# A change to a kernel

A Trainium2 kernel in Tile. Each change is traced through the code before it is run; then its result is given, and at the end why.

## The inputs

From the reference program:

~~~python
D_MODEL = 1024
BATCH = 1
SEQ = 1024
DEPTH = 2
DEC_BATCH = 8
DEC_SEQ = 8
PAST_LEN = 8192
PAGE_SIZE = 128
GLA_HEADS = 4
GLA_DK = D_MODEL // 2
GLA_DV = D_MODEL
GLA_DK_HEAD = GLA_DK // GLA_HEADS
GLA_DV_HEAD = GLA_DV // GLA_HEADS
GATE_RANK = 16
GATE_TAU = 16.0
GLA_CHUNK = 64
WINDOWS = (128, 512, 2048)
DILATIONS = (1, 4, 16)
N_GROUPS = 3
HEAD_DIM = 64
HEADS_PER_GROUP = D_MODEL // HEAD_DIM
KV_HEADS = 4
Q_PER_KV = HEADS_PER_GROUP // KV_HEADS
Q_BLOCK = 128
N_BUCKETS = 32
MAX_EXACT = 16
MAX_DISTANCE = 2048
D_FF = -(-8 * D_MODEL // (3 * 256)) * 256
EPS = 1e-6
kernel_name = 'yoco_gla_dilated_swa_decode_step'
_drawn_inputs = setup_inputs
def setup_inputs(seed: int = 0) -> dict:
    key = jax.random.key(seed)
    ks = jax.random.split(key, 20)
    n_a = DEPTH // 2
    n_b = DEPTH - n_a
    f32 = jnp.float32
    nrm = lambda k, shp, sc: jax.random.normal(k, shp, f32) * sc
    x_prompt = nrm(ks[0], (BATCH, SEQ, D_MODEL), 1.0)
    x_sample = nrm(ks[1], (DEC_BATCH, DEC_SEQ, D_MODEL), 1.0)
    state_gla = nrm(ks[2], (n_a, DEC_BATCH, GLA_HEADS, GLA_DK_HEAD, GLA_DV_HEAD), 0.5)
    cache_win1 = nrm(ks[3], (DEC_BATCH, min(WINDOWS[0], PAST_LEN), 2, KV_HEADS, HEAD_DIM), 1.0)
    cache_win2 = nrm(ks[4], (DEC_BATCH, min(WINDOWS[1], PAST_LEN), 2, KV_HEADS, HEAD_DIM), 1.0)
    cache_win3 = nrm(ks[5], (DEC_BATCH, min(WINDOWS[2], PAST_LEN), 2, KV_HEADS, HEAD_DIM), 1.0)
    norm_g = 1.0 + nrm(ks[6], (DEPTH, 4, D_MODEL), 0.02)
    w_in_a = nrm(ks[7], (n_a, D_MODEL, 2 * GLA_DK + 2 * GLA_DV + GATE_RANK), D_MODEL ** -0.5)
    w_a2 = nrm(ks[8], (n_a, GATE_RANK, GLA_DK), GATE_RANK ** -0.5)
    b_a = nrm(ks[9], (n_a, GLA_DK), 0.1)
    g_onorm = 1.0 + nrm(ks[10], (n_a, GLA_DV_HEAD), 0.02)
    w_o_a = nrm(ks[11], (n_a, GLA_DV, D_MODEL), GLA_DV ** -0.5)
    g_kv = 1.0 + nrm(ks[12], (D_MODEL,), 0.02)
    w_kv = nrm(ks[13], (D_MODEL, N_GROUPS * 2 * KV_HEADS * HEAD_DIM), D_MODEL ** -0.5)
    w_q_b = nrm(ks[14], (n_b, D_MODEL, N_GROUPS * HEADS_PER_GROUP * HEAD_DIM), D_MODEL ** -0.5)
    w_o_b = nrm(ks[15], (n_b, HEADS_PER_GROUP * HEAD_DIM, D_MODEL), (HEADS_PER_GROUP * HEAD_DIM) ** -0.5)
    rel_bias = nrm(ks[16], (N_BUCKETS, N_GROUPS * HEADS_PER_GROUP), 0.1)
    w_gate_up = nrm(ks[17], (DEPTH, D_MODEL, 2 * D_FF), D_MODEL ** -0.5)
    w_down = nrm(ks[18], (DEPTH, D_FF, D_MODEL), D_FF ** -0.5)
    return {'x_prompt': x_prompt, 'x_sample': x_sample, 'state_gla': state_gla,
            'cache_win1': cache_win1, 'cache_win2': cache_win2, 'cache_win3': cache_win3,
            'norm_g': norm_g, 'w_in_a': w_in_a, 'w_a2': w_a2, 'b_a': b_a, 'g_onorm': g_onorm,
            'w_o_a': w_o_a, 'g_kv': g_kv, 'w_kv': w_kv, 'w_q_b': w_q_b, 'w_o_b': w_o_b,
            'rel_bias': rel_bias, 'w_gate_up': w_gate_up, 'w_down': w_down}
def setup_inputs(seed=0):
    import zlib
    import numpy as np
    out = dict(_drawn_inputs(seed))
    spreads = {}
    factors = {'g_kv': 2.885}
    for name, (base, spread) in spreads.items():
        noise = np.random.default_rng([zlib.crc32(name.encode()), seed]).standard_normal(out[name].shape)
        drawn = base * np.exp(spread * noise) if base else spread * noise
        out[name] = __import__('jax').numpy.asarray(drawn.astype(out[name].dtype))
    for name, factor in factors.items():
        out[name] = (out[name] * factor).astype(out[name].dtype)
    return out
~~~

## The kernel

This version passes the check below. Parts that the changes do not touch are left out, as marked.

~~~python
from contextlib import ExitStack
import concourse.bass as bass
import concourse.tile as tile
from concourse import mybir
from concourse._compat import with_exitstack
F32 = mybir.dt.float32
F32R = mybir.dt.float32r
U8 = mybir.dt.uint8
AF = mybir.ActivationFunctionType
ALU = mybir.AluOpType
P = 128
D = 1024
KD = 8
SEQ = 1024
NB = 8
NS = 8
TOK = SEQ + NB * NS
EPS = 1e-6
CH = [(0, 384), (384, 384), (768, 320)]
TT = [[0, 128, 256], [0, 128, 256], [0, 128, 192]]
DFF = 2816
NHC = DFF // P
QSCALE = 128 ** -0.5
LEVELS = [64, 32, 16, 8, 4, 2, 1]
DIL = [1, 4, 16]
# ... lines 26 to 31 stand in the diff
        self.k, self.ahead = k, ahead
        self.plan, self.made, self.at = [], [], 0
    def add(self, src, shape, gain=None, cols=None):
        self.plan.append((src, shape, gain, cols))
        return len(self.plan) - 1
    def _make(self):
        k, nc = self.k, self.k.nc
        src, (a, b), gain, cols = self.plan[len(self.made)]
        n = len(self.made)
        st = k.base.tile([P, D], F32, name=f"ws{n}", tag="ws", bufs=k.nws)
        h = k.base.tile([P, D], F32R, name=f"wh{n}", tag="wh", bufs=k.nw)
        l = k.base.tile([P, D], F32R, name=f"wl{n}", tag="wl", bufs=k.nw)
        v = [t.rearrange("p (a b) -> p a b", b=b) for t in (st, h, l)]
        w = b if cols is None else cols
        with k.tc.high_priority():
            load = nc.sync.dma_start(out=v[0][:, :, :w], in_=src)
            if k.shifts and any(k.u_u[l][3] <= n < k.u_d[l][NHC - 4] for l in range(2)):
                with k.tc.issue_after(load.ins):
                    nc.sync.dma_start(out=k.shifts[0][0], in_=k.shifts[0][1])
                k.shifts.pop(0)
            if cols is not None:
# ... lines 53 to 55 left out
            if gain is None:
# ... lines 57 to 65 left out
        self.made.append((v[1], v[2]))
    def get(self, n):
        while len(self.made) <= min(n + self.ahead, len(self.plan) - 1):
            self._make()
        return self.made[n]
class Kern:
    def __init__(self, ctx, tc, ins, outs, dbg):
        self.ctx, self.tc, self.nc = ctx, tc, tc.nc
# ... lines 74 to 79 stand in the diff
        return f"{s}_{self.n}"
    def ps(self, tag):
        if tag == "mm" and self.three:
            self.turn = (self.turn + 1) % 3
            tag = "mx" if self.turn == 2 else "mm"
        if tag in ("pp", "po"):
            self.turn += 1
            tag = {"pp": "nrm", "po": "mx"}[tag] if self.turn % 2 or not self.free else "mm"
        return self.psum.tile([P, 512], F32, name=self.nm(tag), tag=tag, bufs={"mm": 2, "mx": 1, "aux": 4, "nrm": 1}[tag])
    def U(self, c):
        n = CH[c][1]
        t = "U" if n == 384 else "U2"
        return self.base.tile([P, n], F32R, name=self.nm("u"), tag=t, bufs=32 if n == 384 else 16)
    def Y(self, c, full=False):
        n = 384 if full else CH[c][1]
        t = "Y" if n == 384 else "Y2"
        return self.pool.tile([P, n], F32, name=self.nm("y"), tag=t, bufs=self.bufs[t])
    def T(self, dt=F32):
        return self.pool.tile([P, 384], dt, name=self.nm("t"), tag="T", bufs=self.bufs["T"])
    def H(self, dt=F32):
        return self.pool.tile([P, 384], dt, name=self.nm("h"), tag="H", bufs=self.bufs["H"])
    def small(self, w=4):
        return self.base.tile([P, 8], F32, name=self.nm("s"), tag="small", bufs=12)[:, :w]
# ... lines 103 to 115 stand in the diff
        nt = CH[c][1]
        w = self.W.get(unit)
        for k in range(KD):
            self.mm3(ps[:, :nt], (w[0][:, k, n0:n0 + n], w[1][:, k, n0:n0 + n]),
                     (u[k][c][0][:, :nt], u[k][c][1][:, :nt]), k == 0, k == KD - 1)
    def squares(self, sqs, src, n, k, own=None):
        nc = self.nc
        t = own or self.T()
        nc.scalar.activation(t[:, :n], src, AF.Square)
        if k % 2:
            nc.vector.tensor_add(sqs[-1][:, :n], sqs[-1][:, :n], t[:, :n])
        else:
            sqs.append(t)
    def rstd_col(self, acc, c, width, p):
        nc = self.nc
        accs = acc if isinstance(acc, list) else [acc]
        for x, a in enumerate(accs):
            for j, t0 in enumerate(TT[c]):
                nc.tensor.matmul(p[:, 384 + j:385 + j], lhsT=a[:, t0:t0 + P], rhs=self.ones,
# ... lines 135 to 139 left out
    def rstd(self, acc, c, width):
        p = self.ps("nrm")
        r = self.rstd_col(acc, c, width, p)
        for j, t0 in enumerate(TT[c]):
            self.nc.tensor.transpose(p[:, t0:t0 + P], r[:, j:j + 1].to_broadcast([P, P]), self.ident)
        return p
    def split_u(self, src, c):
        nc, n = self.nc, CH[c][1]
        h, l = self.U(c), self.U(c)
        nc.scalar.activation(h, src[:, :n], AF.Copy)
        nc.vector.tensor_sub(l, src[:, :n], h.bitcast(F32))
        return h, l
    def prenorm(self, u, hs, acc, c, g):
        nc, n = self.nc, CH[c][1]
        rb = self.rstd(acc, c, D)
        for k in range(KD):
            t = self.T()
            if g is None:
                nc.vector.tensor_mul(t[:, :n], hs[k][:, :n], rb[:, :n])
            else:
                nc.vector.scalar_tensor_tensor(
                    out=t[:, :n], in0=hs[k][:, :n], scalar=self.gain(g, k), in1=rb[:, :n],
# ... lines 162 to 165 left out
    def residual(self, c):
        hs = []
# ... lines 168 to 186 left out
    def setup(self):
        nc, tc, ctx = self.nc, self.tc, self.ctx
        self.base = ctx.enter_context(tc.tile_pool(name="base", bufs=1))
        self.psum = ctx.enter_context(tc.tile_pool(name="psum", bufs=1, space=bass.MemoryType.PSUM))
        b = self.base
        self.ident = b.tile([P, P], F32, name="ident")
# ... lines 193 to 218 left out
        def col(src, n0, n=P):
            return W.add(src[:, n0:n0 + n].rearrange("(k p) n -> p k n", p=P), (KD, P), cols=None if n == P else n)
        def col4(src, k0, n0, gain=None):
            return W.add(src[k0 * P:(k0 + 4) * P, n0:n0 + 256].rearrange("(k p) n -> p k n", p=P), (4, 256), gain)
        def col2(src, k0, n0, gain=None):
            return W.add(src[k0 * P:(k0 + 2) * P, n0:n0 + 512].rearrange("(k p) n -> p k n", p=P), (2, 512), gain)
        def row(src, k):
# ... lines 226 to 244 left out
    def ffn_units(self, l, col, row):
# ... lines 246 to 249 left out
        for m in range(NHC // 2):
# ... lines 251 to 253 left out
            for c in (2 * m, 2 * m + 1):
                self.u_d[l][c] = row(dn, c)
    def params(self):
        nc = self.nc
        for x in range(2):
            lm = self.H()
            nc.scalar.dma_start(out=lm, in_=self.i["c_lmask"][:, x * 384:(x + 1) * 384])
            nc.vector.tensor_copy(self.lmask[:, 3 * x:3 * x + 3].rearrange("p l i -> p (l i)"), lm)
        st = self.H()
        nc.scalar.dma_start(out=st[0:64, :P], in_=self.i["norm_g"].rearrange("l f (k p) -> (l f k) p", p=P))
        nc.scalar.dma_start(out=st[64:72, :P], in_=self.i["g_kv"].rearrange("(k p) -> k p", p=P))
        nc.scalar.dma_start(out=st[72:76, :P], in_=self.i["b_a"].rearrange("o (k p) -> (o k) p", p=P))
        nc.scalar.dma_start(out=st[76:78, :P], in_=self.i["g_onorm"].rearrange("o (k p) -> (o k) p", p=P))
        self.wa2 = [self.H(), self.H()]
# ... lines 268 to 270 left out
        pt = self.ps("aux")
        nc.tensor.transpose(pt[:, :78], st[0:78, :P], self.ident[0:78, 0:78])
        nc.scalar.activation(self.gains, pt[:, :78], AF.Copy)
    def bias_rows(self):
        nc = self.nc
        rb = self.H()
        nc.scalar.dma_start(out=rb[0:32, :48], in_=self.i["rel_bias"])
        nc.vector.memset(rb[32:33, :48], NEG)
        for x in range(6):
            g = x % 3
            oh = self.H()
# ... lines 282 to 284 left out
            t = self.H()
            nc.scalar.activation(t[0:16], pb[0:16, :384], AF.Copy)
            nc.scalar.dma_start(out=self.ext[x], in_=t[0:16])
    def cache_shifts(self):
        res = []
        for g, parts in ((2, 8), (1, 2), (0, 1)):
            n = (WIN[g] - NS) // parts
            for b in range(NB):
                to = self.o[7 + g][b].rearrange("w k c d -> w (k c d)")
                src = self.i[f"cache_win{g + 1}"][b].rearrange("w k c d -> w (k c d)")
# ... lines 295 to 322 stand in the diff
            else:
                nc.scalar.activation(h[:, :n], pt[:, :n], AF.Copy)
            self.squares(acc, pt[:, :n], n, k)
            nc.sync.dma_start(out=self.hT[c][k], in_=h[:, :n])
            hs.append(h)
        return hs, acc
    def evac(self, ps, c, scale=None):
        nc, n = self.nc, CH[c][1]
        t = self.Y(c)
        with self.tc.high_priority():
            nc.scalar.activation(t[:, :n], ps[:, :n], AF.Copy, scale=1.0 if scale is None else scale)
        return t
    def proj_v(self, u, h, c):
        nc, n = self.nc, CH[c][1]
        vs = [self.Y(c, full=True) for _ in range(2)]
        wv = [self.W.get(x) for x in self.u_v[h]]
        for j, t0 in enumerate(TT[c]):
            ps = self.ps("mm")
            for k in range(KD):
                w = wv[k // 4]
                self.mm3(ps[:, :256], (u[k][c][0][:, t0:t0 + P], u[k][c][1][:, t0:t0 + P]),
# ... lines 344 to 348 left out
    def gates(self, h, c):
        nc, n = self.nc, CH[c][1]
# ... lines 351 to 355 left out
        nc.scalar.activation(t[:, :n], pz[:, :n], AF.Abs, bias=ba)
        nc.vector.tensor_scalar(m[:, :n], pz[:, :n], ba, 0.0, ALU.add, ALU.min)
        nc.scalar.activation(t[:, :n], t[:, :n], AF.Exp, scale=-1.0)
        nc.scalar.activation(t[:, :n], t[:, :n], AF.Ln, bias=1.0)
# ... lines 360 to 365 left out
    def gla(self, h, c, q, k, b, vs, S):
        nc, n = self.nc, CH[c][1]
        sample = c == 2
        npr = 256 if sample else 384
        nt = npr // P
        mm = nc.tensor.matmul
# ... lines 372 to 386 left out
        for li, s in enumerate(LEVELS):
# ... lines 388 to 391 left out
            fv, bv, qv, kv = vw(f), vw(b), vw(q), vw(k)
# ... lines 393 to 412 left out
        qt, kt = self.H(), self.H()
# ... lines 414 to 416 left out
        last = b[:, :npr].rearrange("p (j i) -> p j i", i=P)[:, :, P - 1:P]
# ... lines 418 to 429 left out
        for j, t0 in enumerate(TT[c]):
# ... lines 431 to 434 left out
        ch = [[], []]
        for j in range(nt):
# ... lines 437 to 451 left out
            S = Sn
        if sample:
            nc.sync.dma_start(out=self.o[2][0, 0, h], in_=S)
            for bb in range(NB):
                Sb = self.H()
                nc.scalar.dma_start(out=Sb[:, :256], in_=self.i["state_gla"][0, bb, h])
                for f in range(2):
                    self.mmc(ch[f], po[f][:, s0 + bb * NS:s0 + (bb + 1) * NS], lhsT=Sb[:, f * P:(f + 1) * P],
# ... lines 460 to 463 left out
                for f in range(2):
                    mm(pS[:, f * P:(f + 1) * P], lhsT=km[64:128, :P], rhs=vs[f][64:128, 256:384], start=True, stop=True)
# ... lines 466 to 468 left out
            for f in range(2):
                self.mmc(ch[f], po[f][:, s0:s1], lhsT=vs[f][64:128, 256:384], rhs=att[64:128, s0:s1], start=False, stop=True)
        acc = self.T()
        nc.scalar.activation(acc[:, :n], po[0][:, :n], AF.Square)
        t = self.T()
        nc.scalar.activation(t[:, :n], po[1][:, :n], AF.Square)
        nc.vector.tensor_add(acc[:, :n], acc[:, :n], t[:, :n])
        rp = self.rstd(acc, c, 256)
# ... lines 477 to 483 left out
        return S
    def proj_a(self, u, c):
        n = CH[c][1]
        ps = self.ps("mm")
        self.gemm(ps, self.u_a, u, c, 0)
        self.nc.scalar.activation(self.aT[32 * c:32 * c + 16, :n], ps[0:16, :n], AF.Copy)
    def proj_qkv(self, u, h, c):
        ps = self.ps("mm")
        self.gemm(ps, self.u_q[h], u, c, 0)
        q = self.evac(ps, c, QSCALE)
        ps = self.ps("mm")
# ... lines 495 to 497 left out
    def proj_r(self, u, c):
        for m in range(8):
            ps = self.ps("mm")
            self.gemm(ps, self.u_r[m], u, c, 0)
            t = self.evac(ps, c)
# ... lines 503 to 514 stand in the diff
        S = None
        for s, (h, c) in enumerate(steps):
            q, k, vs = made[s]
            if s == 11:
                self.first = self.out_prep(0, 0)
            b = self.gates(h, c)
            S = self.gla(h, c, q, k, b, vs, S if c else None)
            if s + 3 < len(steps):
                made.append(self.proj_qkv(u, *steps[s + 3]))
# ... lines 524 to 528 left out
    def out_prep(self, l, c):
        nc, n = self.nc, CH[c][1]
        u = [[None] * 3 for _ in range(KD)]
        for k in range(KD):
            if l == 0:
                t = self.T()
            else:
                if k % 2 == 0:
                    x = self.wslot("wl" if k % 4 else "wh")
# ... lines 538 to 546 left out
    def out_gemm(self, l, u, c):
        nc, n = self.nc, CH[c][1]
        ys, acc = [], self.H()
        for m in range(8):
            ps = self.ps("mm")
            self.gemm(ps, self.u_o[l][m], u, c, 0)
            y = self.evac(ps, c)
            t = self.T() if m else acc
            nc.scalar.activation(t[:, :n], y[:, :n], AF.Square)
            if m:
                nc.vector.tensor_add(acc[:, :n], acc[:, :n], t[:, :n])
            ys.append(y)
        return ys, acc
    def out_norm(self, ys, acc, u2, c, g_post, g_pre, rows):
        nc = self.nc
        hs = self.residual(c)
        acc = self.postnorm(ys, acc, c, g_post, hs, not rows)
        self.prenorm(u2, hs, acc, c, g_pre)
        if rows:
            for j, t0 in enumerate(TT[c]):
                for k0 in range(0, KD, 3):
                    w = min(3, KD - k0) * P
                    pt = self.ps("nrm")
# ... lines 570 to 607 left out
        ws = [self.W.get(self.u_d[l][2 * p + e]) for e in range(2)]
        for m in range(8):
            ps = self.ps("mm")
# ... lines 611 to 654 left out
    def finish_norm(self, c, ys, g_post, u2, g_pre):
        nc, n = self.nc, CH[c][1]
        acc = []
        for k in range(KD):
            self.squares(acc, ys[k][:, :n], n, k)
        hs = self.residual(c)
        acc = self.postnorm(ys, acc, c, g_post, hs, True)
        self.prenorm(u2, hs, acc, c, g_pre)
    def kv_group(self, u, g, cs):
        nc = self.nc
        for c in cs:
            for j, t0 in enumerate(TT[c]):
                smp = c == 2 and j == 2
                ps = self.ps("mm")
                for k in range(KD):
                    w = self.W.get(self.u_kv[g][k // 2])
                    self.mm3(ps, (u[k][c][0][:, t0:t0 + P], u[k][c][1][:, t0:t0 + P]),
                             (w[0][:, k % 2], w[1][:, k % 2]), k == 0, k == KD - 1)
                tok = CH[c][0] + t0
                r = slice(64, 128) if smp else slice(0, P)
                for e in range(2):
                    t = self.T()
                    es = slice(e * 256, (e + 1) * 256)
                    with self.tc.high_priority():
                        if e:
                            nc.vector.tensor_copy(t[r, :256], ps[r, es])
                        else:
                            nc.scalar.activation(t[r, :256], ps[r, es], AF.Copy)
                    if smp:
                        nc.sync.dma_start(out=self.kvn[g][:, es], in_=t[r, :256])
                        continue
                    nc.sync.dma_start(out=self.kvs[g][tok:tok + P, es], in_=t[:, :256])
                    w0 = SEQ - min(WIN[g], SEQ)
                    if tok >= w0:
                        nc.scalar.dma_start(out=self.o[3 + g][0, tok - w0:tok - w0 + P, e].rearrange("t c d -> t (c d)"),
                                            in_=t[:, :256])
        if 2 in cs:
            nc.gpsimd.dma_start(out=self.o[7 + g][:, WIN[g] - NS:].rearrange("b i k c d -> b i (k c d)"),
# ... lines 693 to 702 stand in the diff
                for k in range(KD):
                    w = wq[k // 4]
# ... lines 705 to 710 stand in the diff
                    if n1 < n:
# ... lines 712 to 718 stand in the diff
        for t, off in ((kr[:, :, 0], 0), (kr[:, :, 1], 0), (v, 256)):
            src = self.kvs[g][:, off + c * 64:off + (c + 1) * 64]
            if g == 0:
                nc.sync.dma_start(out=t, in_=src.rearrange("(t p) d -> p t d", p=P))
            elif g == 1:
                tv = t.rearrange("p (r h) d -> p r h d", h=2)
                sv = src.rearrange("(h p r) d -> p h r d", p=P, r=4)
                for h in range(2):
                    nc.sync.dma_start(out=tv[:, :, h], in_=sv[:, h])
            else:
                nc.sync.dma_start(out=t, in_=src.rearrange("(m t) d -> m t d", t=8))
        bias = self.tl("bias", [P, 4, 256 if g < 2 else P])
        ext = self.ext[3 + g]
        nc.sync.dma_start(out=bias, in_=bass.AP(tensor=ext.tensor, offset=ext.offset + 4 * c * 384,
                                                ap=[[1, P], [384, 4], [1, 256 if g < 2 else P]]))
        kT = self.tl("KT", [P, SEQ])
        for hf in range(2):
            pt = self.ps("pp")
            for t in range(4):
                nc.tensor.transpose(pt[:, t * P:(t + 1) * P],
                                    kr[:, hf * 4 + t].rearrange("p e d -> p (e d)"), self.ident)
            if hf:
                nc.vector.tensor_copy(kT[:, 512:], pt)
            else:
                nc.scalar.activation(kT[:, :512], pt, AF.Copy)
        return kT, v, bias
    def attend(self, c, g, q, kT, v, bias):
        nc = self.nc
        mm = nc.tensor.matmul
        og = self.og[g][c]
        for t in range(8):
            if g == 0:
                qv = [x[:, t * P:(t + 1) * P] for x in q]
                first = max(t - 1, 0)
                nk = 2 if t else 1
                dst = og[t * P:(t + 1) * P]
            elif g == 1:
                r, h = t // 2, t % 2
                qv = [x[:, h * 512:(h + 1) * 512].rearrange("p (m r) -> p r m", r=4)[:, r] for x in q]
                first, nk = r * 2, 1 + h
                dst = og[h * 512:(h + 1) * 512].rearrange("(m r) n -> r m n", r=4)[r]
            else:
                qv = [x[:, :SEQ].rearrange("p (m r) -> p r m", r=8)[:, t] for x in q]
                first, nk = t, 1
                dst = og.rearrange("(m r) n -> r m n", r=8)[t]
            w = nk * P
            row = self.tl("row", [P, 264])
            pr = []
            ps = [self.ps("aux") for _ in range(2)]
# ... lines 768 to 775 stand in the diff
                nc.vector.tensor_tensor_reduce(s[:, :w], pv, bias[:, hq, :w][:, ::-1], -1.0, 1e38,
                                               ALU.add, ALU.min, row[:, 256 + hq:257 + hq])
# ... lines 778 to 794 stand in the diff
                for kt in range(nk):
                    self.mmc(ch, po[:, hq * 64:(hq + 1) * 64], lhsT=pT[kt][:, hq * P:(hq + 1) * P],
# ... lines 797 to 807 stand in the diff
            mn = self.small(4)
            nc.vector.tensor_tensor(out=mn, in0=nm[:, 0], in1=nm[:, 1], op=ALU.min)
            nc.vector.tensor_tensor(out=mn, in0=mn, in1=nm[:, 2], op=ALU.min)
            ex = self.tl("st", [P, 3, 4])
            wl = self.tl("st", [P, 3, 4])
            nc.vector.tensor_sub(ex, mn.unsqueeze(1).to_broadcast([P, 3, 4]), nm)
            nc.scalar.activation(ex, ex, AF.Exp)
            nc.vector.tensor_mul(wl, ex, ls)
            sl = self.small(4)
            nc.vector.tensor_add(sl, wl[:, 0], wl[:, 1])
            nc.vector.tensor_add(sl, sl, wl[:, 2])
            nc.vector.reciprocal(sl, sl)
            nc.vector.tensor_mul(ex, ex, sl.unsqueeze(1).to_broadcast([P, 3, 4]))
            for g in range(3):
                ov = m[:, g, :256].rearrange("p (h d) -> p h d", d=64)
                nc.vector.tensor_mul(ov, ov, ex[:, g].unsqueeze(2).to_broadcast([P, 4, 64]))
            nc.vector.tensor_add(m[:, 0, :256], m[:, 0, :256], m[:, 1, :256])
            nc.vector.tensor_add(m[:, 0, :256], m[:, 0, :256], m[:, 2, :256])
            pt = self.ps("po")
            for e in range(2):
                nc.tensor.transpose(pt[:, e * P:(e + 1) * P], m[:, 0, e * P:(e + 1) * P], self.ident)
            t = self.tl("MT", [P, 256])
            nc.scalar.activation(t, pt[:, :256], AF.Copy)
            for e in range(2):
                nc.sync.dma_start(out=self.oT[i // 3][2 * c + e][:, (i % 3) * P:(i % 3 + 1) * P], in_=t[:, e * P:(e + 1) * P])
            yield
    def wslot(self, tag):
        return self.base.tile([P, D], F32, name=self.nm("x"), tag=tag, bufs=self.nw)
    def sample_bias(self, sb, g):
        nc = self.nc
        nc.vector.memset(sb[:, P:P + 2 * NS], NEG)
        dma = nc.gpsimd.dma_start
        for p in range(2):
            ext = self.ext[g][p * 8:(p + 1) * 8]
            for i in range(NS):
                r = slice(p * 64 + i * 8, p * 64 + (i + 1) * 8)
                sh = (i, i // 4, 0)[g]
                n0 = P + p * NS
                dma(out=sb[r, 0:P], in_=ext[:, 127 - sh:255 - sh])
                if g == 0:
                    dma(out=sb[r, n0:n0 + NS], in_=ext[:, 255 - i:263 - i])
                    continue
                dma(out=sb[r, n0 + i:n0 + i + 1], in_=ext[:, 255:256])
                if g == 1 and i >= 4:
                    dma(out=sb[r, n0 + i - 4:n0 + i - 3], in_=ext[:, 254:255])
    def sample_setup(self, g):
        nc = self.nc
        qd, x, st = self.wslot("wh"), self.wslot("wl"), self.wslot("wh")
        nc.gpsimd.memset(qd, 0.0)
        for cc in range(2):
            es = slice(cc * 64, (cc + 1) * 64)
            for p in range(2):
                nc.sync.dma_start(out=st[es, p * 256:(p + 1) * 256].rearrange("d (h t) -> d h t", h=4),
                                  in_=self.qs[g][2 * p + cc].rearrange("h d t -> d h t"))
                sv = st[es, p * 256:(p + 1) * 256].rearrange("d (h b t) -> d b t h", h=4, b=NB)
                dv = qd[es].rearrange("d (b p t c h) -> d b p t c h", b=NB, p=2, c=2, h=4)
                for b in range(NB):
                    nc.gpsimd.tensor_copy(dv[:, b, p, :, cc], sv[:, b])
        kn, sb = x[:, :P], x[:, P:P + P + 2 * NS]
        nc.sync.dma_start(out=st[0:64, 512:768], in_=self.kvn[g][:, 0:256])
        pk = self.ps("pp")
        for p in range(2):
            nc.tensor.transpose(pk[:, p * 64:(p + 1) * 64], st[0:64, 512 + p * P:512 + (p + 1) * P], self.ident[0:64, 0:64])
# ... lines 871 to 877 stand in the diff
        step = WIN[g] // P
        def fetch(kv):
            cw = self.i[f"cache_win{g + 1}"][b, :, kv].rearrange("(m r) c d -> m r (c d)", r=step)
# ... lines 881 to 887 stand in the diff
        def cls(ts, r, p):
            return ts[r // 4][:, (r % 4) * 256 + p * P:(r % 4) * 256 + (p + 1) * P]
        def cols(t, r):
            if g == 0:
                return t
            if g == 2:
                return t[:, r * 8:(r + 1) * 8]
            return t.rearrange("k (e r x) -> k r e x", e=2, r=4)[:, r]
        def half(t, p):
            return t[:, p * 64:(p + 1) * 64]
# ... lines 898 to 910 stand in the diff
                pk = self.ps("pp")
                for y in range(0, xw, P):
                    nc.tensor.transpose(pk[:, y:y + P], src[:, x0 + y:x0 + y + P], self.ident)
                if x0:
                    nc.vector.tensor_copy(t[:, x0:x0 + xw], pk[:, :xw])
                else:
                    nc.scalar.activation(t[:, x0:x0 + xw], pk[:, :xw], AF.Copy)
                yield
            kts.append(t)
        qb = qd[:, b * P:(b + 1) * P]
        pst = self.ps("aux")
# ... lines 922 to 927 stand in the diff
        nc.tensor.transpose(ps[:, :P], st, self.ident)
        mm(ps[:, P:P + 2 * NS], lhsT=qb, rhs=kn.rearrange("d (p t) -> d p t", p=2)[:, :, b * NS:(b + 1) * NS], start=True, stop=True)
        nm, l = self.sml[:, g, 0, b:b + 1], self.sml[:, g, 1, b:b + 1]
        nc.vector.tensor_tensor_reduce(s, ps[:, :P + 2 * NS], sb, -1.0, 1e38, ALU.add, ALU.min, nm)
        nc.scalar.activation(s, s, AF.Exp, bias=nm, scale=-1.0, accum_out=l)
        yield
        pp = self.ps("pp")
        nc.tensor.transpose(pp[:, :P], s[:, :P], self.ident)
        nc.tensor.transpose(pp[0:2 * NS, P:2 * P], s[:, P:], self.ident)
        nc.scalar.activation(pT, pp[:, :P], AF.Copy)
        nc.vector.tensor_copy(pTn, pp[0:2 * NS, P:2 * P])
        yield
        po = self.ps("po")
        ch = []
# ... lines 942 to 947 stand in the diff
        nc.sync.dma_start(out=self.os[g][:, b * P:(b + 1) * P], in_=o)
        yield
    def sample_merge(self):
        nc = self.nc
        o = [self.wslot("wh" if g else "wl") for g in range(3)]
# ... lines 953 to 955 left out
        x = self.wslot("wl")
        mn, sl = x[:, 0:NB], x[:, NB:2 * NB]
        ex = x[:, 16:16 + 3 * NB].rearrange("p (g b) -> p g b", g=3)
        wl = x[:, 64:64 + 3 * NB].rearrange("p (g b) -> p g b", g=3)
        nc.vector.tensor_tensor(out=mn, in0=nm[:, 0], in1=nm[:, 1], op=ALU.min)
        nc.vector.tensor_tensor(out=mn, in0=mn, in1=nm[:, 2], op=ALU.min)
        nc.vector.tensor_sub(ex, mn.unsqueeze(1).to_broadcast([P, 3, NB]), nm)
        nc.scalar.activation(ex, ex, AF.Exp)
        nc.vector.tensor_mul(wl, ex, ls)
        nc.vector.tensor_add(sl, wl[:, 0], wl[:, 1])
        nc.vector.tensor_add(sl, sl, wl[:, 2])
        nc.vector.reciprocal(sl, sl)
        nc.vector.tensor_mul(ex, ex, sl.unsqueeze(1).to_broadcast([P, 3, NB]))
        for g in range(3):
            for hf in range(2):
                pf = self.ps("aux")
                for b in range(4):
                    nc.tensor.transpose(pf[:, b * P:(b + 1) * P], ex[:, g, hf * 4 + b:hf * 4 + b + 1].to_broadcast([P, P]),
                                        self.ident)
                hs = slice(hf * 512, (hf + 1) * 512)
                nc.vector.tensor_mul(o[g][:, hs], o[g][:, hs], pf)
                if g:
                    nc.vector.tensor_add(o[0][:, hs], o[0][:, hs], o[g][:, hs])
        so = self.wslot("wl")
        ov = o[0].rearrange("d (b p t c h) -> d p c h b t", b=NB, p=2, c=2, h=4)
        for p in range(2):
            for cc in range(2):
                for h in range(4):
                    k, e = 4 * p + 2 * cc + h // 2, h % 2
                    nc.vector.tensor_copy(
                        so[e * 64:(e + 1) * 64, k * 64:(k + 1) * 64].rearrange("d (b t) -> d b t", b=NB),
# ... lines 987 to 989 left out
    def finish_out(self, c, ys):
        nc, n = self.nc, CH[c][1]
        xs = []
        for j in range(3):
            x = self.wslot("wl" if j % 2 else "wh")
            nc.sync.dma_start(out=x, in_=self.hr[c][j])
            xs.append(x)
        acc = []
        for k in range(KD):
            self.squares(acc, ys[k][:, :n], n, k)
            nc.scalar.activation(ys[k][:, :n], ys[k][:, :n], AF.Copy, scale=self.gain(7, k))
        r = self.rstd_col(acc, c, D, self.ps("nrm"))
        for j, t0 in enumerate(TT[c]):
            x = xs[j]
            for hf in range(2):
                pt = self.ps("aux")
                for k in range(4):
                    nc.tensor.transpose(pt[:, k * P:(k + 1) * P], ys[hf * 4 + k][:, t0:t0 + P], self.ident)
                xv = x[:, hf * 512:(hf + 1) * 512]
                nc.vector.scalar_tensor_tensor(out=xv, in0=pt, scalar=r[:, j:j + 1], in1=xv, op0=ALU.mult, op1=ALU.add)
            if c == 2 and j == 2:
                nc.sync.dma_start(out=self.o[1].rearrange("b i n -> (b i) n"), in_=x[64:128])
            else:
                nc.sync.dma_start(out=self.o[0][0, CH[c][0] + t0:CH[c][0] + t0 + P], in_=x)
# ... lines 1014 to 1043 stand in the diff
        tc = self.tc
        self.setup()
        with tc.tile_pool(name="p1", bufs=1) as self.pool:
            self.bufs = {"Y": 16, "Y2": 8, "H": 14, "T": 6}
            self.layer0()
            u = [[None] * 3 for _ in range(KD)]
            late = self.out_proj(0, u, 1, 2)
            u1 = [[None] * 3 for _ in range(KD)]
# ... lines 1052 to 1054 left out
            self.kv_group(u1, 0, [1])
            late()
            self.kv_group(u1, 1, [1])
            self.kv_group(u1, 0, [2])
            self.kv_group(u1, 1, [2])
# ... lines 1060 to 1066 stand in the diff
        with tc.tile_pool(name="p4", bufs=1) as self.pool:
            self.bufs = {"Y": 16, "Y2": 8, "H": 14, "T": 6}
            late = self.out_proj(1, u, 5, 6)
            late = self.ffn(1, u, late, self.finish_out)
            late()
        assert not self.shifts
NAMES = ["x_prompt", "x_sample", "state_gla", "cache_win1", "cache_win2", "cache_win3", "norm_g", "w_in_a", "w_a2",
         "b_a", "g_onorm", "w_o_a", "g_kv", "w_kv", "w_q_b", "w_o_b", "rel_bias", "w_gate_up", "w_down"]
def constants():
# ... lines 1076 to 1081 left out
    for g, step in enumerate((1, 4, 16, 1, 4, 8)):
        for x in range(384):
            d = 255 - x if g < 3 else x - 127
            if 0 <= d <= 128 and (g < 5 or d % 2 == 0):
                d *= step
# ... lines 1087 to 1091 left out
    c["c_mask8"] = ((np.arange(P)[:, None] - 64) // NS == np.arange(NB)[None, :]).astype(np.float32)
    return c
@with_exitstack
def yoco_step_kernel(ctx, tc, ins, outs, dbg=None):
    k = Kern(ctx, tc, ins, outs, dbg)
# ... lines 1097 to 1102 left out
def kernel(**inputs):
# ... lines 1104 to 1106 left out
    from concourse import mybir as _mybir
    from concourse.bass_utils import run_bass_kernel_spmd as _run
    nc = _bacc.Bacc("TRN2", target_bir_lowering=False, num_devices=1)
    arrays, ins, outs = {}, {}, []
    host = {name: _np.ascontiguousarray(inputs[name]) for name in NAMES}
    host.update(constants())
    for name, a in host.items():
        arrays[f"in_{name}_dram"] = a
        ins[name] = nc.dram_tensor(f"in_{name}_dram", a.shape, _mybir.dt.from_np(a.dtype), kind="ExternalInput").ap()
    for i, (shape, dtype) in enumerate(_OUTS):
        dt = _mybir.dt.from_np(_np.dtype(dtype))
        outs.append(nc.dram_tensor(f"out_{i}_dram", shape, dt, kind="ExternalOutput").ap())
# ... lines 1119 to 1122 left out
~~~

## The check

Each version is built for the chip and then run in the instruction-level simulator with its race detector on. The run must end, and the outputs must be finite and agree with the reference within bounds. A version can fail by a data race, a semaphore race, a deadlock, NaN or inf, wrong values, a read of memory that it has not written, or a refusal by the build. The simulator fills memory that was never written with NaN and refuses most reads of bytes that still belong to an earlier tile. Tile gives a tile its slot at its first write; tiles of one tag take their slots in the order in which the code first writes them, while other ready work may be reordered; a deadlock over slots is found when the kernel is built.

## Change 1, to the kernel above

~~~diff
--- before.py
+++ after.py
@@ -26,6 +26,7 @@
 WIN = [128, 512, 2048]
 NEG = -1e30
 ORDER = [2, 1, 0]
+LEAD = 10
 CLASSES = [1, 4, 8]
 class Weights:
     def __init__(self, k, ahead=2):
@@ -74,6 +75,7 @@
         self.i, self.o, self.dbg = ins, outs, dbg
         self.nws, self.nw = 2, 8
         self.three, self.free, self.turn = True, False, 0
+        self.pace = None
         self.n = 0
     def nm(self, s):
         self.n += 1
@@ -103,13 +105,16 @@
     def mmc(self, chain, *args, **kw):
         m = self.nc.tensor.matmul(*args, **kw)
         if chain:
-            self.tc.add_manual_dep(
-                m.ins, chain[-1], mybir.DependencyInfo(mybir.DependencyClass.NoSync, mybir.DependencyReason.DATA),
-                reason="one accumulation at a time in a bank")
+            self.after(m, chain[-1])
         chain.append(m.ins.name)
+    def after(self, m, name):
+        self.tc.add_manual_dep(
+            m.ins, name, mybir.DependencyInfo(mybir.DependencyClass.NoSync, mybir.DependencyReason.DATA), reason="order")
     def mm3(self, out, w, x, start, stop):
         mm = self.nc.tensor.matmul
-        mm(out, lhsT=w[0], rhs=x[0], start=start, stop=False)
+        m = mm(out, lhsT=w[0], rhs=x[0], start=start, stop=False)
+        if self.pace and start is not None:
+            self.after(m, self.pace)
         mm(out, lhsT=w[0], rhs=x[1], start=False, stop=False)
         mm(out, lhsT=w[1], rhs=x[0], start=False, stop=stop)
     def gemm(self, ps, unit, u, c, n0, n=P, kk=None):
@@ -295,28 +300,30 @@
                 res += [(to[x * n:(x + 1) * n], src[NS + x * n:NS + (x + 1) * n]) for x in range(parts)]
         return res
     def load_x(self, c):
-        nc, n = self.nc, CH[c][1]
-        t0 = CH[c][0]
+        nc, t0 = self.nc, CH[c][0]
         xs = []
         for j in range(3):
-            pieces = []
-            for q in range(3):
-                t = self.H()
-                w = 384 if q < 2 else 256
-                if c == 2 and j == 2:
-                    src = self.i["x_sample"].rearrange("b s d -> (b s) d")[:, q * 384:q * 384 + w]
-                    nc.sync.dma_start(out=t[0:64, :w], in_=src)
-                else:
-                    nc.sync.dma_start(out=t[:, :w], in_=self.i["x_prompt"][0, t0 + j * P:t0 + (j + 1) * P, q * 384:q * 384 + w])
-                pieces.append(t)
-            xs.append(pieces)
+            if c == 2 and j == 2:
+                src, r = self.i["x_sample"].rearrange("b s d -> (b s) d"), 64
+            else:
+                src, r = self.i["x_prompt"][0, t0 + j * P:t0 + (j + 1) * P], P
+            views = []
+            step = D if c == 0 else 384
+            for n0 in range(0, D, step):
+                x = self.wslot("wl" if j % 2 else "wh") if c == 0 else self.H()
+                w = min(step, D - n0)
+                nc.sync.dma_start(out=x[0:r, :w], in_=src[:, n0:n0 + w])
+                views += [x[0:r, k * P:(k + 1) * P] for k in range(w // P)]
+            xs.append(views)
+        return xs
+    def turn_x(self, c, xs):
+        nc, n = self.nc, CH[c][1]
         hs, acc = [], []
         for k in range(KD):
             pt = self.ps("aux")
             for j in range(3):
                 m = 64 if (c == 2 and j == 2) else P
-                nc.tensor.transpose(pt[:, j * P:j * P + m], xs[j][k // 3][0:m, (k % 3) * P:(k % 3) * P + P],
-                                    self.ident[0:m, 0:m])
+                nc.tensor.transpose(pt[:, j * P:j * P + m], xs[j][k], self.ident[0:m, 0:m])
             h = self.Y(c)
             if k % 2:
                 nc.vector.tensor_copy(h[:, :n], pt[:, :n])
@@ -503,12 +510,15 @@
             self.nc.sync.dma_start(out=self.rT[c][m], in_=t[:, :CH[c][1]])
     def layer0(self):
         u = [[None] * 3 for _ in range(KD)]
+        xs = [self.load_x(0)]
         self.params()
         self.aT = self.H()
         steps = [(h, c) for h in range(4) for c in range(3)]
         made = []
         for c in range(3):
-            hs, acc = self.load_x(c)
+            hs, acc = self.turn_x(c, xs[c])
+            if c < 2:
+                xs.append(self.load_x(c + 1))
             self.prenorm(u, hs, acc, c, 0)
             self.proj_a(u, c)
             made.append(self.proj_qkv(u, 0, c))
@@ -693,10 +703,10 @@
                                 in_=self.kvn[g].rearrange("(b i) n -> b i n", i=NS))
     def tl(self, tag, shape, dt=F32):
         return self.pool.tile(shape, dt, name=self.nm(tag), tag=tag, bufs=self.bufs[tag])
-    def proj_cq(self, u, c, g):
+    def proj_cq(self, u, c, g, q):
         nc = self.nc
         wq = [self.W.get(x) for x in self.u_cq[c, g]]
-        q = [self.tl("Q", [P, SEQ]) for _ in range(2)]
+        q += [self.tl("Q", [P, SEQ]) for _ in range(2)]
         for j in range(2):
             for ch, (t0, n) in enumerate(CH):
                 ps = self.ps("mm")
@@ -705,6 +715,7 @@
                     js = slice(j * P, (j + 1) * P)
                     self.mm3(ps[:, :n], (w[0][:, k % 4, js], w[1][:, k % 4, js]),
                              (u[k][ch][0][:, :n], u[k][ch][1][:, :n]), k == 0, k == KD - 1)
+                    yield
                 n1 = min(n, SEQ - t0)
                 with self.tc.high_priority():
                     nc.scalar.activation(q[j][:, t0:t0 + n1], ps[:, :n1], AF.Copy, scale=0.125)
@@ -712,7 +723,6 @@
                         qn = self.tl("qn", [P, NB * NS])
                         nc.scalar.activation(qn, ps[:, n1:n], AF.Copy, scale=0.125)
             nc.sync.dma_start(out=self.qs[g][c][2 * j:2 * j + 2].rearrange("e d t -> (e d) t"), in_=qn)
-        return q
     def attend_load(self, c, g):
         nc = self.nc
         kr, v = self.tl("K", [P, 8, 2, 64]), self.tl("V", [P, 8, 64])
@@ -768,8 +778,8 @@
             for hp in range(2):
                 for e in range(2):
                     es = slice(e * 64, (e + 1) * 64)
-                    mm(ps[e][:, hp * 256:hp * 256 + w], lhsT=qv[hp][es], rhs=kT[es, first * P:first * P + w],
-                       start=True, stop=True)
+                    m = mm(ps[e][:, hp * 256:hp * 256 + w], lhsT=qv[hp][es], rhs=kT[es, first * P:first * P + w],
+                           start=True, stop=True)
             for hq in range(4):
                 pv = ps[hq % 2][:, (hq // 2) * 256:(hq // 2) * 256 + w]
                 s = self.tl("S", [P, 256])
@@ -778,17 +788,19 @@
                 nc.scalar.activation(s[:, :w], s[:, :w], AF.Exp, bias=row[:, 256 + hq:257 + hq], scale=-1.0,
                                      accum_out=row[:, 260 + hq:261 + hq])
                 pr.append(s)
+            yield m.ins.name
             pT = []
             for kt in range(nk):
                 pp = self.ps("pp")
                 for hq in range(4):
-                    nc.tensor.transpose(pp[:, hq * P:(hq + 1) * P], pr[hq][:, kt * P:(kt + 1) * P], self.ident)
+                    m = nc.tensor.transpose(pp[:, hq * P:(hq + 1) * P], pr[hq][:, kt * P:(kt + 1) * P], self.ident)
                 x = self.tl("PT", [P, 512])
                 if (t + kt) % 2:
                     nc.vector.tensor_copy(x, pp)
                 else:
                     nc.scalar.activation(x, pp, AF.Copy)
                 pT.append(x)
+                yield m.ins.name
             po = self.ps("po")
             ch = []
             for hq in range(4):
@@ -797,11 +809,11 @@
                              rhs=v[:, first + kt], start=kt == 0, stop=kt == nk - 1)
             nc.scalar.activation(row[:, :256], po[:, :256], AF.Copy)
             nc.sync.dma_start(out=dst, in_=row)
-            yield
+            yield ch[-1]
     def merge(self, c):
         nc = self.nc
         for i in range(8):
-            m = self.wslot("wl" if i % 2 else "wh")[:, :792].rearrange("p (g n) -> p g n", g=3)
+            m = self.wslot("wl")[:, :792].rearrange("p (g n) -> p g n", g=3)
             for g in range(3):
                 nc.sync.dma_start(out=m[:, g], in_=self.og[g][c][i * P:(i + 1) * P])
             nm, ls = m[:, :, 256:260], m[:, :, 260:264]
@@ -871,7 +883,7 @@
         nc.scalar.activation(kn, pk[:, :P], AF.Copy)
         self.sample_bias(sb, g)
         return qd, kn, sb
-    def sample(self, g, b, qd, kn, sb):
+    def sample(self, g, b, qd, kn, sb, tags):
         nc = self.nc
         mm = nc.tensor.matmul
         n = CLASSES[g]
@@ -881,7 +893,7 @@
             res = []
             for x in range(0, n, 4):
                 w = min(4, n - x)
-                t = self.wslot("wl" if x else "wh")
+                t = self.wslot(tags[x // 4])
                 nc.sync.dma_start(out=t[:, :w * 256].rearrange("m (r n) -> m r n", r=w), in_=cw[:, x:x + w])
                 res.append(t)
             return res
@@ -898,13 +910,13 @@
         ks = fetch(0)
         yield
         vs = fetch(1)
-        sc = self.wslot("wl")
+        sc = self.wslot(tags[0]) if self.free else self.tl("sc", [P, 912])
         st, s, pT, pTn, o, vn = (sc[:, 0:128], sc[:, 128:272], sc[:, 272:400], sc[0:16, 400:528], sc[:, 528:656], sc[0:16, 656:912])
         for p in range(2):
             nc.sync.dma_start(out=vn[p * NS:(p + 1) * NS], in_=self.kvn[g][b * NS:(b + 1) * NS, 256:512])
         kts = []
         for x, src in enumerate(ks):
-            t = self.wslot("wl" if x else "wh")
+            t = self.wslot(tags[x])
             w = min(1024, n * 256)
             for x0 in range(0, w, 512):
                 xw = min(512, w)
@@ -922,6 +934,7 @@
         for r in range(n):
             for p in range(2):
                 mm(cols(half(pst, p), r), lhsT=cls(kts, r, p), rhs=cols(half(qb, p), r), start=True, stop=True)
+            yield
         nc.scalar.activation(st, pst[:, :P], AF.Copy)
         yield
         ps = self.ps("aux")
@@ -942,6 +955,8 @@
         for p in range(2):
             for r in range(n):
                 self.mmc(ch, cols(half(po, p), r), lhsT=cls(vs, r, p), rhs=cols(half(pT, p), r), start=not ch, stop=False)
+                if r % 2:
+                    yield
         for p in range(2):
             self.mmc(ch, half(po, p), lhsT=vn[:, p * P:(p + 1) * P], rhs=half(pTn, p), start=False, stop=p == 1)
         nc.scalar.activation(o, po[:, :P], AF.Copy)
@@ -1014,30 +1029,52 @@
     def cross(self, u):
         seq = [(c, g) for g in ORDER for c in range(4)]
         side = []
-        def samples(smp, g, bs):
+        def samples(smp, g, bs, tags=("wh", "wl")):
             for b in bs:
-                yield from self.sample(g, b, *smp)
-        def advance():
+                yield from self.sample(g, b, *smp, tags)
+        def advance(last=False):
             for e in list(side):
-                for _ in range(e[1]):
+                e[2] += e[1]
+                while e[2] >= 1 or last:
+                    e[2] -= 1
                     if next(e[0], self) is self:
                         side.remove(e)
                         break
-        q = self.proj_cq(u, *seq[0])
+        marks = []
+        q = []
+        for _ in self.proj_cq(u, *seq[0], q):
+            pass
         for x, (c, g) in enumerate(seq):
             kvb = self.attend_load(c, g)
-            if x == len(seq) - 1:
+            end = x == len(seq) - 1
+            steps = 24 if g == 2 else 32
+            if end:
                 self.free = True
                 smp = self.sample_setup(g)
-                side += [[samples(smp, g, range(e, NB, 2)), 4] for e in range(2)]
-            for _ in self.attend(c, g, q, *kvb):
+                side += [[samples(smp, g, range(e, NB, 2), (("wh",), ("wl",))[e]), 1.5, 0] for e in range(2)]
+            else:
+                qn = []
+                proj = [self.proj_cq(u, *seq[x + 1], qn), 48 / steps, 0]
+                side.insert(0, proj)
+            for m in self.attend(c, g, q, *kvb):
+                marks.append(m)
+                self.pace = marks[-LEAD] if len(marks) >= LEAD else None
                 advance()
-            if x + 1 < len(seq):
-                q = self.proj_cq(u, *seq[x + 1])
-            if c == 3 and x + 1 < len(seq):
-                side.append([samples(self.sample_setup(g), g, range(NB)), 3])
+            if not end:
+                if proj in side:
+                    for _ in proj[0]:
+                        pass
+                    side.remove(proj)
+                q = qn
+                if c == 3:
+                    while side:
+                        advance()
+                    side.append([samples(self.sample_setup(g), g, range(NB)), {2: 2.0, 1: 1.2}[g], 0])
             if g == ORDER[-1]:
-                side.append([self.merge(c), 2])
+                side.append([self.merge(c), 0.4, 0])
+        self.pace = None
+        for e in side:
+            e[1] = 1
         while side:
             advance()
     def run(self):
@@ -1060,7 +1097,7 @@
             self.bias_rows()
             self.kv_group(u1, 2, [0, 1, 2])
         with tc.tile_pool(name="p3", bufs=1) as self.pool:
-            self.bufs = {"Q": 4, "KT": 2, "K": 1, "V": 2, "bias": 2, "S": 8, "PT": 3, "row": 3, "MT": 2, "st": 6, "qn": 2}
+            self.bufs = {"Q": 4, "KT": 2, "K": 1, "V": 2, "bias": 2, "S": 8, "PT": 3, "row": 3, "MT": 2, "st": 6, "qn": 2, "sc": 1}
             self.three = False
             self.cross(u1)
             self.three, self.free = True, False
~~~

### Trace

1. Hunks in order.
 - `LEAD = 10` and `self.pace = None` are new names.
 - `mmc` now calls the new `after`. `mm3` adds a NoSync edge to `self.pace`.
 - `load_x` splits into load and `turn_x`. Chunk 0 uses `wh`/`wl` slots, the others use `H`.
 - `layer0` loads one chunk ahead.
 - `proj_cq` becomes a generator that fills `q`, with a yield per k.
 - `attend` yields names of PE instructions, 2+nk per t.
 - `merge` always takes `wl`.
 - `sample` takes `tags`, puts `sc` in its own pool tag unless `free`, and yields inside the score and output loops.
 - `cross` has fractional rates, and p3 gains `"sc": 1`.

2. `load_x` shapes. For chunk 0, `step = D` gives one [128,1024] tile per j and 8 views. Otherwise n0 = 0, 384, 768 with w = 384, 384, 256 gives 3+3+2 = 8 views. For c=2, j=2, r=64 and the transpose uses `ident[0:64, 0:64]`. `turn_x` reads only `views[k]`, so every byte read was loaded. It uses neither `t0` nor `src`.

3. `H` slots (14). Do early loads overfill them? `wa2` holds 2, `aT` 1 and a loaded chunk 9, which makes 12. `xs.append(self.load_x(c + 1))` comes after `turn_x(c)` has read the previous nine, so 12 is the peak. `prenorm`, `proj_a` and `proj_qkv` show `T`, `Y` and `mm` tiles in their printed lines. Chunk 0 takes two `wh` and one `wl`, beside at most a few weights out of 8. It fits.

4. The pace edge. `start is not None` is always true, so the first matmul of each `mm3` waits for `marks[-LEAD]`. All marks are matmuls or transposes, so both ends are on PE, and the mark is traced before the matmul. The edge therefore runs forward in code order and cannot close a cycle by itself. It orders no data; data edges still come from tile accesses. `self.pace = None` ends it before p4.

5. Trip counts in `cross`. `attend` yields 24 times for g=2 (nk=1), 28 for g=1, and 3+7·4 = 31 for g=0. The projection yields 2·3·8 = 48 times. At g=2, 24·2 = 48 nexts leave the tail undone; at g=1, 28·1.5 = 42; at g=0, 31·1.5 = 46. In every case `for _ in proj[0]: pass` finishes it before `q = qn`, so both `Q` tiles and the `qs` stores are complete in code order. `Q` then needs 2 in use plus 2 being filled, against 4 bufs. `proj in side` compares lists by a generator's identity, so the right entry is removed.

6. `wh`/`wl` (8 each) during g=1 attends. `get` makes units through n+2 by the printed default, so two current units plus two ahead hold 4 of each tag. Sample g=2 holds `qd` plus `ks[0]`, `vs[0]`, `kts[0]` in `wh` = 4, and `x` plus `ks[1]`, `vs[1]`, `kts[1]` in `wl` = 4. Both sums are exactly 8. The old `sc` would have made `wl` 9, but `self.tl("sc", [P, 912])` took it out. The constructor call for `Weights` is left out; the count uses the default.

7. During g=0 attends, sample g=1 (n=4) holds `qd`, `ks`, `vs`, `kts` in `wh`: 4+4 = 8. `wl` has weights 4, `x` 1 and one merge tile, which dies before its yield: 6.

8. The tail. Sample g=1 has 15 yields, 120 in all. Three attends give 93 advances, and 93·1.2 = 111.6 gives 111 nexts, so the eighth sample stands at yield 6 when `sample_setup(0)` runs. Then `wh` has 2 prefetched weights, old `qd`, `vs`, `kts`, and new `qd` and `st`: 7. On the second advance the old sample, first in `side`, is at yield 8 or 9 with `kts` dead. `wh` has weights 2, `vs` 1, old `qd` at most 1, new `qd` 1, and the new chain. Does that chain hold 4? For n=1 the single transpose group reads `ks` to its end before `kts` is written, so it holds 3. The sum is at most 8. `wl` stays at or below 8 too, a merge tile included.

9. PSUM tiles held over yields. `pst` now spans yields: 1 of `aux`, beside attend's two, of 4. In the tail two `pst` plus attend's two make 4 once the old one is copied out at yield 8.

10. `po` spans yields in `sample`: `if r % 2: yield`. Not `free`, `po` maps to `mx`, one buffer, and `attend` then asks for `mx` while the sample's sum is open. Is this a slot deadlock? Attend's first write must await the sample's copy-out. What remains for the sample is `mmc` reading `vs`, `vn`, `pT`, `pTn`, all written earlier, then `nc.scalar.activation(o, ...)`. None needs attend's `po`, and these matmuls carry no pace edge; `mmc` chains only on its own list. They are ready work that can go ahead, after which `mx` frees. A merge waiting for `mx` resolves likewise. For g=0, n=1 never reaches the yield.

11. Does interleaving corrupt a sum? The Trainium skill's PSUM page says `first_mm` clears bits over a whole bank. Each open sum owns a full-bank tile ([P,512] F32), so the projection's `mm`, the sample's `mx` and attend's `aux` occupy separate banks. The `ch` chain still keeps the first `start=not ch` matmul ahead of the rest.

12. `sc` with one buffer: the next sample's `vn` load follows the previous `o` store, in code order. All of `st`, `s`, `pT`, `pTn`, `vn`, `o` are written before they are read, as before.

13. Space. p3 is Q 16384, KT 8192, K 4096, V 4096, bias 8192, S 8192, PT 6144, row 3168, MT 2048, st about 384 (32-byte rounding), qn 512 and sc 3648: 65056 bytes. p1 is 24576+10240+21504+9216, plus 1536 for tag `G`, = 67072 and already fits over the same base pool. The margin is 2016 bytes under 32-byte rounding; a coarser rounding could cross p1's size, though not necessarily SBUF's limit.

14. DRAM reads. `sample_setup(g)` runs after c=3 of its group, whose `qs` stores were traced earlier. `merge(c)` starts after `attend` has stored `og[0][c]`. `while side` drains older samples before the next setup, except in the tail counted in step 8.

15. Weighing. The riskiest access is attend's `po` write to the single `mx` buffer while a sample's sum is open; it is closed because the sample's remaining `mmc` work depends on nothing later. Next are the exact-8 slot counts, which hold with the default `ahead=2`. No printed line yields a race or wrong data, so a pass is forecast, with a slot deadlock as the main residual risk.

Verdict before the run: it passes the check (chance of passing: 77 in 100).

### Result

The version passed the check.

## Why change 1 passed

A near version deadlocked:

~~~text
DeadlockException: Deadlock detected!
Tile ws127_18456 (needed by I-18459, InstDMACopy from kernel.py::48) is waiting for a slot of tag 'ws' of pool 'base' (bufs=2); all of that tag's slots are held by ws125_17753, ws126_17765.
Tile nrm_2496_17106 (needed by I-17107, InstMatmult from kernel.py::920) is waiting for a slot of tag 'nrm' of pool 'psum' (bufs=1); all of that tag's slots are held by nrm_2494_17090.
Tile x_2493_17089 (needed by I-17095, InstActivation from kernel.py::924) is waiting for a slot of tag 'wl' of pool 'base' (bufs=8); all of that tag's slots are held by wl121_16471, wl122_16483, wl123_17024, wl124_17036, x_2464_16903, x_2484_17054, x_2486_17058, x_2487_17060.
[cut]
~~~

From that version to this one (the hunks that bear on the fault; 11 others are left out):

~~~diff
--- before.py
+++ after.py
@@ -906,5 +911,5 @@
         yield
         vs = fetch(1)
-        sc = self.wslot("wl")
+        sc = self.wslot(tags[0]) if self.free else self.tl("sc", [P, 912])
         st, s, pT, pTn, o, vn = (sc[:, 0:128], sc[:, 128:272], sc[:, 272:400], sc[0:16, 400:528], sc[:, 528:656], sc[0:16, 656:912])
         for p in range(2):
@@ -1091,5 +1098,5 @@
             self.kv_group(u1, 2, [0, 1, 2])
         with tc.tile_pool(name="p3", bufs=1) as self.pool:
-            self.bufs = {"Q": 4, "KT": 2, "K": 1, "V": 2, "bias": 2, "S": 8, "PT": 3, "row": 3, "MT": 2, "st": 6, "qn": 2}
+            self.bufs = {"Q": 4, "KT": 2, "K": 1, "V": 2, "bias": 2, "S": 8, "PT": 3, "row": 3, "MT": 2, "st": 6, "qn": 2, "sc": 1}
             self.three = False
             self.cross(u1)
~~~

The place most likely to break is tag `wl`, which has 8 slots, while a g=2 sample runs beside a projection that is now interleaved with attend. The projection keeps four weight tiles alive. The sample needs `x` from `sample_setup`, then `ks[1]`, `vs[1]` and `kts[1]`. That makes exactly eight, because `sc = self.wslot(tags[0]) if self.free else self.tl("sc", [P, 912])` and `"sc": 1` move the scratch tile out of the tag.

The near version wrote `sc = self.wslot("wl")`. Its message lists `wl121` to `wl124` plus `x_2464`, `x_2484`, `x_2486` and `x_2487` as holders, which fits four weights, `x`, `ks[1]`, `vs[1]` and `sc`. The ninth, `x_2493`, is wanted by an activation, so likely `kts[1]`. `nrm_2494` then stays held and `nrm_2496` waits. Attend's transposes also use `nrm`, and projection matmuls, if paced there as here (the near version's pacing lines are not printed), wait on attend, so the weights are likely never released; the message is cut.

The starting kernel ran the projection after attend, with about two prefetched weights live: two plus five is seven. The rule is the slot count per tag, from the code and the message. Tile found the deadlock while building, so nothing reached a chip.

The trace in hindsight. The forecast was right. Step 6 decided it: it counted four weights plus four sample tiles in `wl` and noted that the old `sc` would have made nine, which is what the near version's message shows. Step 15 ranked the single `mx` buffer above this count, though the near run broke on the count. Step 14 is wrong on one detail: for g=0 `sample_setup(g)` runs before the attend of c=3, not after it, though that chunk's `qs` stores are still traced earlier, so its conclusion holds. Step 6 rested on the printed default `ahead=2`, since the constructor call is left out; the four weights in the message agree with it. The pass settles the doubts about `mx` in step 10, the tail count in step 8 and the space in step 13, for the build and simulator only.

To carry over. When work that was sequential is interleaved as generators, add up per tag every tile alive at once from all the streams, prefetched weights included, and compare with `bufs`; a long-lived scratch tile in a shared tag can be the one too many.
